# A change to a kernel

A Trainium2 kernel in Tile. Each change is traced through the code before it is run; then its result is given, and at the end why.

## The inputs

From the reference program:

~~~python
D_MODEL = 1024
BATCH = 1
SEQ = 1024
DEPTH = 2
HEAD_DIM = 64
N_HEADS_TOTAL = D_MODEL // HEAD_DIM
N_MEM_HEADS = 4
N_MIX_HEADS = N_HEADS_TOTAL - N_MEM_HEADS
D_MIX = N_MIX_HEADS * HEAD_DIM
D_MEMQ = N_MEM_HEADS * HEAD_DIM
MEM_TOKENS = 256
D_FF = 2816
CONV_WIDTH = 3
ROPE_THETA = 10000.0
Q_BLOCK = 128
DILATED_BRANCHES = ((128, 1), (512, 4), (2048, 16))
N_MIXERS = 2
N_A_LAYERS = (DEPTH + 1) // 2
N_B_LAYERS = DEPTH // 2
FOX_IN = 3 * D_MIX + N_MIX_HEADS + D_MEMQ
DIL_IN = 3 * D_MIX + D_MEMQ
NORM_EPS = 1e-6
NEG = -1e30
kernel_name = 'hybrid_fox_dilated_memory_convffn'
_drawn_inputs = setup_inputs
def setup_inputs(seed: int = 0) -> dict:
    key = jax.random.key(seed)
    ks = jax.random.split(key, 16)
    f32 = jnp.float32
    nrm = lambda k, shape, scale: jax.random.normal(k, shape, f32) * scale
    forget_bias_init = 3.0
    return {
        'x': nrm(ks[0], (BATCH, SEQ, D_MODEL), 1.0),
        'mem': nrm(ks[1], (BATCH, MEM_TOKENS, D_MODEL), 1.0),
        'norm_mix': 1.0 + nrm(ks[2], (DEPTH, D_MODEL), 0.1),
        'norm_mem': 1.0 + nrm(ks[3], (DEPTH, D_MODEL), 0.1),
        'norm_ffn': 1.0 + nrm(ks[4], (DEPTH, D_MODEL), 0.1),
        'w_in_fox': nrm(ks[5], (N_A_LAYERS, D_MODEL, FOX_IN), D_MODEL ** -0.5),
        'b_forget': forget_bias_init + nrm(ks[6], (N_A_LAYERS, N_MIX_HEADS), 0.5),
        'w_in_dil': nrm(ks[7], (N_B_LAYERS, D_MODEL, DIL_IN), D_MODEL ** -0.5),
        'w_mem_kv': nrm(ks[8], (DEPTH, D_MODEL, 2 * D_MEMQ), D_MODEL ** -0.5),
        'w_out': nrm(ks[9], (DEPTH, D_MODEL, D_MODEL), D_MODEL ** -0.5),
        'w_up': nrm(ks[10], (DEPTH, D_MODEL, 2 * D_FF), D_MODEL ** -0.5),
        'conv_w': nrm(ks[11], (DEPTH, CONV_WIDTH, 2 * D_FF), CONV_WIDTH ** -0.5),
        'conv_b': nrm(ks[12], (DEPTH, 2 * D_FF), 0.02),
        'w_down': nrm(ks[13], (DEPTH, D_FF, D_MODEL), D_FF ** -0.5),
        'norm_final': 1.0 + nrm(ks[14], (D_MODEL,), 0.1),
    }
def setup_inputs(seed=0):
    import zlib
    import numpy as np
    out = dict(_drawn_inputs(seed))
    spreads = {}
    factors = {'norm_mem': 4.923, 'conv_b': 2.773}
    for name, (base, spread) in spreads.items():
        noise = np.random.default_rng([zlib.crc32(name.encode()), seed]).standard_normal(out[name].shape)
        drawn = base * np.exp(spread * noise) if base else spread * noise
        out[name] = __import__('jax').numpy.asarray(drawn.astype(out[name].dtype))
    for name, factor in factors.items():
        out[name] = (out[name] * factor).astype(out[name].dtype)
    return out
~~~

## The kernel

This version passes the check below. Parts that the changes do not touch are left out, as marked.

~~~python
import itertools
import concourse.bass as bass
from concourse import mybir
from concourse._compat import with_exitstack
F32 = mybir.dt.float32
R32 = mybir.dt.float32r
BF16 = mybir.dt.bfloat16
AF = mybir.ActivationFunctionType
ALU = mybir.AluOpType
AX = mybir.AxisListType
P = 128
T = 1024
KD = 8
NT = T // P
HT = 512
MT = 256
NMIX = 12
NPAIR = NMIX // 2
FFC = 22
GROUPS = [4, 4, 4, 4, 2, 4]
EPS = 1e-6
WC = 512
BIG = 3.0e38
@with_exitstack
def trunk(ctx, tc, a, out):
    nc = tc.nc
    sb = ctx.enter_context(tc.tile_pool(name="sb", bufs=1))
    pp = ctx.enter_context(tc.tile_pool(name="ps", bufs=1, space=bass.MemoryType.PSUM))
    dram = ctx.enter_context(tc.tile_pool(name="dram", bufs=1, space=bass.MemoryType.DRAM))
    def big(name, dt=R32):
        return sb.tile([P, 8, 2 * P], dt, tag="v", name=name, bufs=3)
    def qk(name, dt=R32):
        return sb.tile([P, T], dt, tag="qk", name=name, bufs=10)
    def ptt(name, shape, dt=R32):
        return sb.tile(shape, dt, tag="pt", name=name, bufs=6)
    def yt(name):
        return sb.tile([P, T], F32, tag="P", name=name, bufs=3)
    def tab(name):
        return sb.tile([P, T], F32, tag="tab", name=name, bufs=3)
    def sqt(name, dt=F32):
        return sb.tile([P, HT], dt, tag="sq", name=name, bufs=5)
    def small(name, w=4, tag="m", bufs=8):
        return sb.tile([P, w], F32, tag=tag, name=name, bufs=bufs)
    PS = pp.tile([P, 8, HT], F32, name="PS")
    BANKS = {"s": (0, 1, 2), "tp": (3, 4), "p": (5, 6), "o": (7,)}
    rot = {}
    busy = set()
    def bank_of(key, ids):
        while True:
            rot[key] = rot.get(key, -1) + 1
            b = ids[rot[key] % len(ids)]
            if b not in busy:
                rot["last"] = b
                return PS[:, b, :]
    def bank(tag):
        return bank_of(tag, BANKS[tag])
    def psp():
        return bank("p")
    ident = sb.tile([P, P], F32, name="ident")
    ones = sb.tile([P, P], F32, name="ones")
    identb = sb.tile([P, P], BF16, name="identb")
    trim = sb.tile([P, P], BF16, name="trim")
    gains = sb.tile([P, 7, KD], F32, name="gains")
    mhalf = sb.tile([P, 4], F32, name="mhalf")
    nc.vector.memset(ones, 1.0)
    nc.vector.memset(mhalf, -0.5)
    warm = small("warm")
    nc.scalar.activation(warm, mhalf, AF.Square)
    nc.scalar.dma_start(gains, a["gains"])
    nc.scalar.dma_start(ident, a["c_ident"])
    nc.scalar.dma_start(identb, a["c_identb"])
    nc.scalar.dma_start(trim, a["c_trim"])
    o_scr = [[dram.tile([P, T], F32, name=f"oscr{l}_{c}") for c in range(KD)] for l in range(2)]
    h_scr = [[dram.tile([P, HT], F32, name=f"hscr{c}_{h}") for h in range(2)] for c in range(KD)]
    hf_scr = [[[dram.tile([P, HT], F32, name=f"hfscr{l}_{c}_{h}") for h in range(2)] for c in range(KD)]
              for l in range(2)]
    g_scr = [[dram.tile([P, T], F32, name=f"gscr{l}_{j}") for j in range(FFC)] for l in range(2)]
    c_scr = dram.tile([NMIX, T], F32, name="cscr")
    def move(dst, src):
        nc.sync.dma_start(dst.bitcast(F32) if dst.dtype == R32 else dst,
                          src.bitcast(F32) if src.dtype == R32 else src)
    def load_w(src, cols=1024, home=None):
        hi = home("whi", [P, 1024]) if home else sb.tile([P, 1024], R32, tag="whi", name="whi", bufs=3)
        lo = home("wlo", [P, 1024]) if home else sb.tile([P, 1024], R32, tag="wlo", name="wlo", bufs=3)
        if isinstance(src, list):
            ends = list(itertools.accumulate(x.shape[-1] for x in src))
            parts = [(x, slice(e - x.shape[-1], e)) for x, e in zip(src, ends)]
        else:
            if len(src.shape) == 3:
                src = src.rearrange("p k n -> p (k n)")
            ws = [slice(c0, min(cols, c0 + WC)) for c0 in range(0, cols, WC)]
            parts = [(src[:, w], w) for w in ws]
        for part, w in parts:
            n = w.stop - w.start
            raw = sb.tile([P, WC], F32, tag="wraw", name="wraw", bufs=4)
            nc.sync.dma_start(raw[:, :n], part)
            nc.scalar.copy(hi[:, w], raw[:, :n])
            nc.gpsimd.tensor_tensor(lo[:, w], raw[:, :n], hi[:, w].bitcast(F32), op=ALU.subtract)
        return hi, lo
    def x_tiles(half):
        return (sb.tile([P, KD, HT], R32, tag=f"xh{half}", name=f"xh{half}"),
                sb.tile([P, KD, HT], R32, tag=f"xl{half}", name=f"xl{half}"))
    def norm_rb(acc, psum, n=4):
        return list(norm_stages(acc, psum, n))[-1]
    def norm_stages(acc, psum, n=4):
        st = psum()
        for t in range(n):
            nc.tensor.matmul(st[:, t:t + 1], lhsT=acc[:, t * P:(t + 1) * P], rhs=ones[:, 0:1], start=True, stop=True)
        ms = small("nms")
        nc.vector.tensor_scalar(ms[:, :n], st[:, :n], 1.0 / T, EPS, op0=ALU.mult, op1=ALU.add)
        rs = small("nrs")
        nc.gpsimd.tensor_tensor(rs[:, :n], ms[:, :n], mhalf[:, :n], op=ALU.pow)
        dg = sqt("dg").rearrange("p (n q) -> p n q", n=4)
        nc.vector.tensor_tensor(dg[:, :n, :], ident.unsqueeze(1).to_broadcast([P, n, P]),
                                rs[:, :n].unsqueeze(2).to_broadcast([P, n, P]), op=ALU.mult)
        yield None
        rb = psum()
        nc.tensor.matmul(rb[:, :n * P], lhsT=ones, rhs=dg[:, :n, :], start=True, stop=True)
        yield rb
    def square_acc(acc, h, first, sq=None):
        w = h.shape[-1]
        if first:
            nc.scalar.activation(acc[:, :w], h, AF.Square)
            return
        sq = (sq or sqt)("sq")
        nc.scalar.activation(sq[:, :w], h, AF.Square)
        nc.vector.tensor_tensor(acc[:, :w], acc[:, :w], sq[:, :w], op=ALU.add)
    def norm_split(h_k, rb, gi, hi, lo):
        for k in range(KD):
            w = h_k(k).shape[-1]
            xn = sqt("xn")
            nc.vector.scalar_tensor_tensor(xn[:, :w], h_k(k), gains[:, gi, k:k + 1], rb[:, :w],
                                           op0=ALU.mult, op1=ALU.mult)
            nc.scalar.copy(hi(k), xn[:, :w])
            eng = nc.gpsimd if k % 2 else nc.vector
            eng.tensor_tensor(lo(k), xn[:, :w], hi(k).bitcast(F32), op=ALU.subtract)
    def mm3g(ps, whi, wlo, xhi, xlo, nk, cost=0, first=True, last=True):
        b = rot.get("last")
        busy.add(b)
        for k in range(nk):
            nc.tensor.matmul(ps, lhsT=whi(k), rhs=xhi(k), start=(first and k == 0), stop=False)
            nc.tensor.matmul(ps, lhsT=whi(k), rhs=xlo(k), start=False, stop=False)
            nc.tensor.matmul(ps, lhsT=wlo(k), rhs=xhi(k), start=False, stop=(last and k == nk - 1))
            yield 3 * cost
        busy.discard(b)
    def run(g):
        for _ in g:
            pass
    def mm3(*args):
        run(mm3g(*args))
    def cols(w, n=P):
        return lambda k: w[:, k * n:(k + 1) * n]
    def put_v(dst, ps):
        s = ps.rearrange("p (h d) -> p h d", h=2)
        f = dst.rearrange("p h (s d) -> p (h s) d", s=2)
        dh = f[:, 0::3, :]
        nc.scalar.copy(dh, s)
        nc.vector.tensor_tensor(f[:, 1:3, :], s, dh.bitcast(F32), op=ALU.subtract)
    def mem_norm(l):
        four = lambda t: t.rearrange("p (k t) -> p k t", k=4)
        mh = [four(qk(f"mh{i}") if l == 0 else ptt(f"mh{i}", [P, T])) for i in range(2)]
        ml = [four(sb.tile([P, T], R32, tag="tab", name=f"ml{i}", bufs=3)) for i in range(2)]
        macc = sqt("macc")
        def rows(k):
            t = sqt("mT").rearrange("p (k t) -> p k t", k=2)
            nc.sync.dma_start(t, a["memT"][:, k:k + 2, :])
            return t
        for k in range(0, KD, 2):
            t = rows(k)
            for x in range(2):
                square_acc(macc, t[:, x, :], k + x == 0)
        yield
        for rb in norm_stages(macc, psp, 2):
            yield
        mhk, mlk = (lambda k: mh[k // 4][:, k % 4, :]), (lambda k: ml[k // 4][:, k % 4, :])
        for k in range(0, KD, 2):
            t = rows(k)
            for x in range(2):
                nc.vector.scalar_tensor_tensor(t[:, x, :], t[:, x, :], gains[:, 3 * l + 1, k + x:k + x + 1], rb[:, :MT],
                                               op0=ALU.mult, op1=ALU.mult)
            hi, lo = (m[k // 4][:, k % 4:k % 4 + 2, :] for m in (mh, ml))
            nc.scalar.copy(hi, t)
            (nc.gpsimd if k % 4 else nc.vector).tensor_tensor(lo, t, hi.bitcast(F32), op=ALU.subtract)
        MEM[l] = mhk, mlk
    def mem_kv(l, mhk, mlk, kms, vm):
        for c in range(2):
            hi, lo = load_w(a["wkm"][l, c])
            ps = psp()
            mm3(ps[:, :MT], cols(hi), cols(lo), mhk, mlk, KD)
            t = sqt("kmn", R32).rearrange("p (x t) -> p x t", x=2)
            nc.scalar.copy(t[:, 0, :], ps[:, :MT])
            nc.vector.tensor_tensor(t[:, 1, :], ps[:, :MT], t[:, 0, :].bitcast(F32), op=ALU.subtract)
            for half in range(2):
                src = t[half * 64:half * 64 + 64, :, :]
                move(kms[c][0:64, :, half, :], src)
                move(kms[c][64:128, :, half, :], src)
            yield
        ps = [bank("s") for _ in range(2)]
        for i in range(2):
            hi, lo = load_w(a["wvm"][l, i])
            for t in range(2):
                ts_ = slice(t * P, (t + 1) * P)
                mm3(ps[t][:, :256], lambda k: mhk(4 * i + k)[:, ts_], lambda k: mlk(4 * i + k)[:, ts_],
                    cols(hi, 256), cols(lo, 256), 4, 0, i == 0, i == 1)
            yield
        for t in range(2):
            for pr in range(2):
                put_v(vm[:, t, 2 * pr:2 * pr + 2, :], ps[t][:, pr * P:(pr + 1) * P])
    X = [None, None]
    MEM = {}
    NEXT = []
    O = {}
    H = {}
    HC = {}
    PART = {}
    KORD = list(range(NPAIR - 2)) + [NPAIR, NPAIR + 1, NPAIR - 2, NPAIR - 1]
    def h_tiles(half):
        if half == 0:
            t = [big("h0", F32).rearrange("p a b -> p (a b)").rearrange("p (n t) -> p n t", n=4) for _ in range(2)]
            H[0] = lambda n: t[n // 4][:, n % 4, :]
            HC[0] = lambda c: t[c // 2][:, 2 * (c % 2):2 * (c % 2) + 2, :]
        else:
            t = big("h1", F32).rearrange("p a b -> p (a b)").rearrange("p (n t) -> p n t", n=4)
            u = [yt("h1").rearrange("p (n t) -> p n t", n=2) for _ in range(2)]
            H[1] = lambda n: t[:, n, :] if n < 4 else u[n // 2 - 2][:, n % 2, :]
            HC[1] = lambda c: t[:, 2 * c:2 * c + 2, :] if c < 2 else u[c - 2]
    def load_h(l, n, half, dst=None):
        nc.sync.dma_start((dst or H[half])(n), a["xT"][:, n, half * HT:half * HT + HT] if l == 0 else h_scr[n][half])
    def load_o(l, half):
        if (l, half) in O:
            return O[l, half]
        oh, ol = O[l, half] = x_tiles(half)
        for c in KORD[:-1]:
            raw = sqt("oraw")
            nc.sync.dma_start(raw, o_scr[l][c][:, half * HT:half * HT + HT])
            nc.scalar.copy(oh[:, c, :], raw)
            nc.gpsimd.tensor_tensor(ol[:, c, :], raw, oh[:, c, :].bitcast(F32), op=ALU.subtract)
        return oh, ol
    def residual(ps, n, half, src=None):
        nc.vector.tensor_tensor(H[half](n), (src or H[half])(n), ps, op=ALU.add)
    def x_split(half, rb, gi):
        X[half] = x_tiles(half)
        xh, xl = X[half]
        norm_split(H[half], rb, gi, lambda k: xh[:, k, :], lambda k: xl[:, k, :])
    def out_rest(l, half, acc, psum, order):
        oh, ol = O[l, half]
        late = None
        whole = [n for kind, n in order if kind == "c"]
        ws = {whole[0]: load_w(a["wo"][l, whole[0]])}
        wl = load_w(a["wol"][l])
        yield
        for i, (kind, n) in enumerate(order):
            if kind == "f":
                hi, lo, ks = *wl, [(NPAIR - 1, n)]
            else:
                m = whole.index(n) + 1
# ... lines 257 to 272 left out
    TS = {}
    def t_tile(i):
        if i < 4:
            t = sb.tile([P, 2, 4, HT], R32, tag=("xh0", "xl0", "xh1", "xl1")[i], name=f"t{i}")
            TS[i] = lambda x, c: t[:, x, 2 * c:2 * c + 2, :]
        else:
            us = []
            for u in range(4):
                tag, n = (("qk", 10), (("whi", "wlo")[u % 2], 3), (("whi", "wlo", "tab", "tab")[u], 3))[i - 4]
                us.append(sb.tile([P, T], R32, tag=tag, name=f"t{i}", bufs=n).rearrange("p (k t) -> p k t", k=2))
            TS[i] = lambda x, c: us[2 * x + c]
        return TS[i]
    def t_k(i, x):
        return lambda k: TS[i](x, k // 2)[:, k % 2, :]
    def quarter(r, h, c):
        return HC[h](2 * r + c)
    SUM = {}
    def t_sum(i, c, a0, a1, op, dst=None):
        SUM[i, c] = yt("tsum").rearrange("p (k t) -> p k t", k=2) if dst is None else dst
        nc.vector.tensor_tensor(SUM[i, c], a0, a1, op=op)
    def t_cast(i, c):
        t = TS[i] if i in TS else t_tile(i)
        nc.scalar.copy(t(0, c), SUM[i, c])
    def t_rest(i, c):
        nc.vector.tensor_tensor(TS[i](1, c), SUM[i, c], TS[i](0, c).bitcast(F32), op=ALU.subtract)
    def norm_in_place(l, half, rb, order):
        for k in order:
            nc.vector.scalar_tensor_tensor(H[half](k), H[half](k), gains[:, 3 * l + 2, k:k + 1], rb,
                                           op0=ALU.mult, op1=ALU.mult)
    RB = {}
    def up_x0(l):
        TS.clear()
        for c in range(2):
            norm_in_place(l, 0, RB[l], (2 * c, 2 * c + 1))
            SUM[0, c] = quarter(0, 0, c)
            t_cast(0, c)
        yield
        for c in range(2):
            t_rest(0, c)
            yield
        norm_in_place(l, 0, RB[l], (4, 5))
        for c in range(2):
            t_sum(1, c, quarter(1, 0, c), quarter(0, 0, c), ALU.subtract)
            t_cast(1, c)
            if c == 0:
                norm_in_place(l, 0, RB[l], (6, 7))
            yield
            t_rest(1, c)
            yield
    def attention_phase(l):
        with tc.manual_schedule(engines={mybir.EngineType.PE}):
            if l == 0:
                z = small("z", NT * NMIX, "z", 1).rearrange("p (t h) -> p t h", t=NT)
                bfb = small("bfb", NMIX, "bfb", 1)
                nc.scalar.dma_start(bfb, a["bf"])
            vts = {}
            def proj_v(g):
                wf = (l == 0 and g == 0)
                n = 268 if wf else 256
                kb = 3 if wf else 4
                hl, tiles = [], []
                def half_of(half):
                    if half == 0:
                        if wf:
                            hl.extend(load_w(a["wvf"][:, 3 * i:min(3 * i + 3, KD), :], cols=n * min(3, KD - 3 * i))
                                      for i in range(3))
                        else:
                            hl.extend(load_w(a[f"wv{l}"][g, i]) for i in range(2))
                        tiles.extend(big("vt").rearrange("p t (h d) -> p t h d", h=2) for _ in range(2))
                        vts[2 * g], vts[2 * g + 1] = tiles
                    xh, xl = X[half]
                    for tt in range(4):
                        t = 4 * half + tt
                        ts_ = slice(tt * P, tt * P + P)
                        ps = psp()
                        yield from mm3g(ps[:, :n], lambda k: xh[:, k, ts_], lambda k: xl[:, k, ts_],
                                        lambda k: hl[k // kb][0][:, (k % kb) * n:(k % kb) * n + n],
                                        lambda k: hl[k // kb][1][:, (k % kb) * n:(k % kb) * n + n], KD, 113)
                        if wf:
                            nc.vector.tensor_tensor(z[:, t, :], ps[:, 256:268], bfb, op=ALU.add)
                        for pr in range(2):
                            put_v(tiles[pr][:, t, :, :], ps[:, pr * P:(pr + 1) * P])
                return half_of(0), half_of(1)
            def proj_fm(hl, half, rope):
                hi, lo = hl
                hs = slice(half * HT, half * HT + HT)
                xh, xl = X[half]
                ps = psp()
                yield from mm3g(ps, cols(hi), cols(lo), lambda k: xh[:, k, :], lambda k: xl[:, k, :], KD, 216)
                if not rope:
                    return ps, nc.vector
                q, qr, qs = sqt("ropeq"), sqt("roper"), sqt("ropeqs")
                nc.scalar.copy(qr, ps)
                nc.vector.tensor_tensor(q, ps, ropec[:, hs], op=ALU.mult)
                for b in range(4):
                    nc.sync.dma_start(qs[32 * b:32 * b + 32, :], qr[32 * (b ^ 1):32 * (b ^ 1) + 32, :])
                nc.gpsimd.tensor_tensor(qs, qs, ropes[:, hs], op=ALU.mult)
                nc.vector.tensor_tensor(q, q, qs, op=ALU.add)
                return q, nc.gpsimd
            def proj_q(wi, half, dst, rope):
                if half == 0:
                    dst["w" + str(wi)] = load_w(a[f"wq{l}"][wi])
                    dst["q"] = qk("qa"), qk("qb")
                src, eng = yield from proj_fm(dst["w" + str(wi)], half, rope)
                hs = slice(half * HT, half * HT + HT)
                for i, t in enumerate(dst["q"]):
                    r, o = slice(64 * i, 64 * i + 64), slice(64 - 64 * i, 128 - 64 * i)
                    nc.scalar.copy(t[r, hs], src[r, :])
                    eng.tensor_tensor(t[o, hs], src[r, :], t[r, hs].bitcast(F32), op=ALU.subtract)
            def proj_k(wi, half, dst, rope):
                if half == 0:
                    dst["w" + str(wi)] = load_w(a[f"wq{l}"][wi])
                    dst["k"], dst["kl"] = (qk("ka"), qk("kb")), (qk("kla"), qk("klb"))
                src, eng = yield from proj_fm(dst["w" + str(wi)], half, rope)
                hs = slice(half * HT, half * HT + HT)
                for i, (t, u) in enumerate(zip(dst["k"], dst["kl"])):
                    r, o = slice(64 * i, 64 * i + 64), slice(64 - 64 * i, 128 - 64 * i)
                    nc.scalar.copy(t[r, hs], src[r, :])
                    move(t[o, hs], t[r, hs])
                    eng.tensor_tensor(u[r, hs], src[r, :], t[r, hs].bitcast(F32), op=ALU.subtract)
                    move(u[o, hs], u[r, hs])
            ops = {p: {} for p in range(NPAIR)}
            def pair_q(p, half):
                return proj_q(2 + 2 * p, half, ops[p], l == 1)
            def pair_k(p, half):
                return proj_k(3 + 2 * p, half, ops[p], l == 1)
            def scores(y, m, qst, kst, klt, i, nk, bias, tri):
                qs = slice(i * P, (i + 1) * P)
                npc = (nk + HT - 1) // HT
                for pc in range(npc):
                    c0, c1 = pc * HT, min(nk, pc * HT + HT)
                    s = bank("s")
                    mask = tri and pc == npc - 1
                    sw = s[:, :c1 - c0]
                    nc.tensor.matmul(sw, lhsT=qst[:, qs], rhs=kst[:, c0:c1], start=True, stop=False)
                    nc.tensor.matmul(sw, lhsT=qst[:, qs], rhs=klt[:, c0:c1], start=False, stop=not mask)
                    if mask:
                        nc.tensor.matmul(s[:, c1 - c0 - P:c1 - c0], lhsT=identb, rhs=trim, start=False, stop=True)
# ... lines 411 to 418 left out
            def transpose_p(y, j0, nj, ph, pl):
                tp = bank("tp").rearrange("p (j q) -> p j q", j=4)
                for jj in range(nj):
                    j = j0 + jj
                    nc.tensor.transpose(tp[:, jj, :], y[:, j * P:(j + 1) * P], ident)
                nc.scalar.copy(ph, tp[:, :nj, :])
                nc.vector.tensor_tensor(pl, tp[:, :nj, :], ph.bitcast(F32), op=ALU.subtract)
            def fold(o, odd, c, half):
                rows = slice(64, 128) if odd else slice(0, 64)
                other = slice(0, 64) if odd else slice(64, 128)
                t = sqt("fold")
                nc.scalar.copy(t[rows, :], o[other, :])
                nc.vector.tensor_tensor(t[rows, :], o[rows, :], t[rows, :], op=ALU.add)
                if c == NPAIR - 1:
                    oh, ol = load_o(l, half)
                    nc.scalar.copy(oh[rows, c, :], t[rows, :])
                    nc.vector.tensor_tensor(ol[rows, c, :], t[rows, :], oh[rows, c, :].bitcast(F32), op=ALU.subtract)
                    return
                nc.sync.dma_start(o_scr[l][c][rows, half * HT:half * HT + HT], t[rows, :])
            def new_m():
                return small("m")
            def mem_attn(qms, kms, vm, fill):
                ys, pts = {}, {}
                seq = [(c, hh, i) for c in range(2) for hh in range(2) for i in range(NT // 2)]
                D = 1
                for s in range(len(seq) + D + 1):
# ... lines 445 to 486 left out
                    fill.go(.3)
            def out_part(half, rows):
                oh, ol = load_o(l, half)
                if half == 0:
# ... lines 491 to 503 left out
            def out_last():
                acc = sqt("acc")
                order = [("c", 6)] + [("f", n) for n in range(6)] + [("c", 7)]
                yield from out_rest(l, 0, acc, lambda: bank_of("fin", (0, 1, 2)), order)
                for rb in norm_stages(acc, psp):
                    if rb is not None:
                        RB[l] = rb
                    yield
            def forget():
# ... lines 513 to 530 left out
                for half in range(2):
                    ps = psp()
                    nt = 4 * half + 4
                    for t in range(nt):
                        c0 = max(t * P - half * HT, 0)
                        g0 = half * HT + c0 - t * P
                        nc.tensor.matmul(ps[:NMIX, c0:HT], lhsT=lf[:, t * NMIX:(t + 1) * NMIX],
                                         rhs=cu[:, g0:g0 + HT - c0], start=(t == 0), stop=(t == nt - 1))
                    nc.scalar.copy(crow[:NMIX, half * HT:half * HT + HT], ps[:NMIX, :])
                nc.sync.dma_start(c_scr, crow[:NMIX, :])
            class Fill:
                def __init__(self):
                    self.q, self.now, self.credit, self.rate = [], 0, 0.0, 0.0
                def add(self, gen, cst, dl, early=-1000, name=None):
                    self.q.append([gen, cst, dl, early, name])
                def at(self, now):
                    self.now, cum, self.rate = now, 0.0, 0.0
                    for it in self.q:
                        if it[3] > now:
                            break
                        cum += it[1]
                        self.rate = max(self.rate, cum / max(it[2] - now, 0.5))
                    self.credit = min(self.credit, 0.0)
                def go(self, frac):
                    self.credit += self.rate * frac
                    while self.credit > 0 and self.q and self.q[0][3] <= self.now:
                        self.step()
                def step(self):
                    cst = next(self.q[0][0], None)
                    if cst is None:
                        self.q.pop(0)
                    else:
                        self.credit -= cst
                        self.q[0][1] -= cst
                def need(self, name):
                    while any(it[4] == name for it in self.q):
                        self.step()
                def drain(self):
                    while self.q:
                        self.step()
            def x_load(half):
                hs = slice(half * HT, half * HT + HT)
                xs = []
                for k in range(0, KD, 2):
                    t = yt("xT") if half and k < 4 else ptt("xT", [P, T], F32)
                    t = t.rearrange("p (k t) -> p k t", k=2)
                    xs.append(t)
                    for kk in range(2):
                        nc.sync.dma_start(t[:, kk, :], a["xT"][:, k + kk, hs])
                return xs
            def x_norm(half, xs):
                acc = sqt("xacc")
                for k in range(KD):
                    square_acc(acc, xs[k // 2][:, k % 2, :], k == 0,
                               lambda name: sb.tile([P, HT], F32, tag="v", name=name, bufs=3))
                yield
                for rb in norm_stages(acc, psp):
                    yield
                X[half] = x_tiles(half)
                xh, xl = X[half]
                norm_split(lambda k: xs[k // 2][:, k % 2, :], rb, 0, lambda k: xh[:, k, :], lambda k: xl[:, k, :])
            none = iter(())
            xn = [none, none]
            if l == 0:
                run(mem_norm(0))
                xn[0] = x_norm(0, x_load(0))
                next(xn[0])
            vk = big("vk").rearrange("p a b -> p (a b)")
            km = yt("km").bitcast(R32)
            kms = [k.rearrange("p (x h t) -> p x h t", x=2, h=2) for k in (vk[:, T:], km)]
            vm = vk[:, :T].rearrange("p (t h d) -> p t h d", t=2, h=4)
            nx = NEXT[0] if l else none
            for i, _ in enumerate(mem_kv(l, *MEM[l], kms, vm)):
                if i:
                    next(xn[0], None)
                next(nx, None)
            run(nx)
            qmd = [{}, {}]
            for half in range(2):
                if l == 0 and half == 0:
                    xn[1] = x_norm(1, x_load(1))
                    next(xn[1])
                for c in range(2):
                    run(proj_q(c, half, qmd[c], False))
                    next(xn[1], None)
                run(xn[1])
            qms = [d["q"] for d in qmd]
            if l == 1:
                ropec, ropes, toep = tab("ropec"), tab("ropes"), tab("toep")
                nc.sync.dma_start(ropec, a["c_ropec"])
                nc.sync.dma_start(ropes, a["c_ropes"])
                nc.sync.dma_start(toep, a["c_toep"])
            fill = Fill()
            QK, V, OP = 24 * 216, 96 * 113, 21 * 216
            v0 = proj_v(0)
# ... lines 626 to 635 left out
            else:
# ... lines 637 to 640 left out
                fill.add(v0[1], V, 6, name=("vb", 0))
            mem_attn(qms, kms, vm, fill)
            while len(fill.q) > l:
                fill.step()
# ... lines 645 to 656 left out
            fill.add(out_part(1, 4), 4 * OP, 98, 84, "o1")
            seq = [(p, hh, i) for p in range(NPAIR) for hh in range(2) for i in range(NT)]
            st = {}
            D = 2
            def emit_s(s):
# ... lines 662 to 675 left out
            def emit_t(s):
                p, hh, i = seq[s]
                y = st.pop(("y", s))
                iw = slice((i % 2) * P, (i % 2 + 1) * P)
                for jb in range(i // 4 + 1):
                    key = ("pt", s // 2, jb)
                    if key not in st:
                        st[key] = (ptt("pth", [P, 4, MT]), ptt("ptl", [P, 4, MT]))
                    ph, pl = st[key]
                    nj = min(4, i + 1 - 4 * jb)
                    transpose_p(y, 4 * jb, nj, ph[:, :nj, iw], pl[:, :nj, iw])
# ... lines 687 to 702 left out
            LAST = len(seq) - 5 + D + 1
# ... lines 704 to 740 left out
    def qk_set(name, shape):
        return qk(name)
    def ffn_phase(l):
        with tc.manual_schedule(engines={mybir.EngineType.PE}):
            ffn(l)
    def ffn(l):
        ALL = (5, 6, 7, 0, 3, 1, 4, 2)
        TURN = (4, 5, 6, 7, 0, 1, 2, 3)
        cw = small("cw", 2 * FFC * 4, "cw", 1).rearrange("p (c j) -> p c j", j=4)
        nc.sync.dma_start(cw, a["cw"][:, l])
        V, G = nc.vector, nc.gpsimd
        A, R = {}, {}
        sets = itertools.cycle([ptt] * 3 + [qk_set] * 3)
        two = lambda t: t.rearrange("p (q n) -> p q n", q=2)
        def w_set():
            home = next(sets)
            return two(home("ahi", [P, 1024])), two(home("alo", [P, 1024]))
        def w_raw(j):
            if j < 2:
                r0, r1 = two(tab("araw")), two(tab("araw"))
            else:
                r = big("araw", F32).rearrange("p a b -> p (a b)").rearrange("p (q n) -> p q n", q=4)
                r0, r1 = r[:, 0:2, :], r[:, 2:4, :]
            for t, m, r in ((r0[:, 0, :], 1, 1), (r1[:, 0, :], 1, 0), (r0[:, 1, :], 0, 0), (r1[:, 1, :], 0, 1)):
                nc.sync.dma_start(t, a["wu"][l, 2 * j + m, :, r * WC:r * WC + WC])
            R[j] = r0, r1
            A[j] = {}
        def w_split(j, part, eng):
            src, (hi, lo), ms = R[j, part]
            nc.scalar.copy(hi, src)
            eng.tensor_tensor(lo, src, hi.bitcast(F32), op=ALU.subtract)
        def w_alpha(j):
            r0, r1 = R[j]
            s = two(yt("asum") if j == 1 else tab("asum"))
            V.tensor_tensor(s, r0, r1, op=ALU.add)
            h, lo = w_set()
            A[j][2], A[j][5] = ((h[:, i, :], lo[:, i, :]) for i in range(2))
            return s, h, lo
        def w_beta(j):
            h, lo = w_set()
            A[j][4], A[j][3] = ((h[:, i, :], lo[:, i, :]) for i in range(2))
            return R[j][0], h, lo
        def w_delta(j):
            r0, r1 = R[j]
            for i in range(2):
                V.tensor_tensor(r1[:, i, :], r1[:, i, :], r0[:, 1 - i, :], op=ALU.subtract)
            h, lo = w_set()
            A[j][6], A[j][7] = ((h[:, i, :], lo[:, i, :]) for i in range(2))
            return r1, h, lo
        def w_gamma(j):
            r0, _ = R[j]
            V.tensor_tensor(r0[:, 1, :], r0[:, 1, :], r0[:, 0, :], op=ALU.add)
            h, lo = (sb.tile([P, WC], R32, tag="wraw", name="adia", bufs=4) for _ in range(2))
            A[j][1] = h, lo
            return r0[:, 1, :], h, lo
        def cast(o):
            nc.scalar.copy(o[1], o[0])
        def rest(o, eng):
            eng.tensor_tensor(o[2], o[0], o[1].bitcast(F32), op=ALU.subtract)
        def prep(j, fs, eng):
            for f in fs:
                o = f(j)
                cast(o)
                rest(o, eng)
        XI = {2: 0, 4: 1, 3: 2, 5: 3, 1: 4, 6: 5, 7: 6}
        S = {}
        def product(j, m, b):
            w, x = A[j][m], XI[m]
            mm3(PS[:, b, :], cols(w[0]), cols(w[1]), t_k(x, 0), t_k(x, 1), 4)
            S[j, m] = PS[:, b, :]
        def s_copy(j, m):
            S[j, "s", m] = sqt("s")
            nc.scalar.copy(S[j, "s", m], S[j, m])
        def s_diff(j):
            S[j, "d"] = sqt("d")
            G.tensor_tensor(S[j, "d"], S[j, "s", 3], S[j, "s", 2], op=ALU.subtract)
        def s_e(j):
            V.tensor_tensor(S[j, "d"], S[j, 1], S[j, "d"], op=ALU.add)
        def u21(j):
            V.tensor_tensor(S[j, 4], S[j, 4], S[j, "s", 2], op=ALU.add)
        def u12(j):
            V.tensor_tensor(S[j, 5], S[j, 5], S[j, "s", 3], op=ALU.add)
        def u22(j):
            V.tensor_tensor(S[j, 6], S[j, 6], S[j, "d"], op=ALU.add)
        def g_1(j):
            V.tensor_tensor(S[j, "s", 2], S[j, 4], S[j, "d"], op=ALU.add)
        def g_2(j):
            V.tensor_tensor(S[j, "s", 2], S[j, "s", 2], S[j, 5], op=ALU.subtract)
        def u11(j):
            V.tensor_tensor(S[j, 7], S[j, 7], S[j, "s", 2], op=ALU.add)
        CV = {}
        def conv_a(j, s, b):
            u = PS[:, b + 2 - 2 * s:b + 4 - 2 * s, :].rearrange("p a t -> p (a t)")
            w = lambda i: cw[:, 2 * j + s, i:i + 1]
            t = yt("cv")
            CV[j, s] = t, u, w
            nc.scalar.activation(t, u, AF.Identity, bias=w(3), scale=w(2))
        def conv_d(j, s, d):
            t, u, w = CV[j, s]
            V.scalar_tensor_tensor(t[:, d:], u[:, :T - d], w(2 - d), t[:, d:], op0=ALU.mult, op1=ALU.add)
        def silu(j):
            t = CV[j, 1][0]
            nc.scalar.activation(t, t, AF.Silu)
        def gated(j):
            v, g = CV[j, 0][0], CV[j, 1][0]
            G.tensor_tensor(v, v, g, op=ALU.mult)
            nc.sync.dma_start(g_scr[l][j], v)
        def whole(j, b):
            conv_a(j, 1, b)
            conv_d(j, 1, 1)
            conv_d(j, 1, 2)
            silu(j)
            conv_a(j, 0, b)
            conv_d(j, 0, 1)
            conv_d(j, 0, 2)
            gated(j)
        def s_less(j):
            S[j, "d"] = S[j, "s", 2]
            G.tensor_tensor(S[j, "d"], S[j, "s", 3], S[j, "s", 2], op=ALU.subtract)
        def g_0(j):
            S[j, "s", 2] = S[j, "s", 3]
        acc = sqt("acc")
# ... lines 863 to 1070 left out
        def g_split(k, half, t):
            raw = sqt("graw")
            nc.sync.dma_start(raw, g_scr[l][k][:, half * HT:half * HT + HT])
            nc.scalar.copy(t[:, 0, :], raw)
            nc.vector.tensor_tensor(t[:, 1, :], raw, t[:, 0, :].bitcast(F32), op=ALU.subtract)
            return t
        g1 = []
        def g1_tile(k):
            if k < 8:
                if k % 4 == 0:
                    g1.append(sb.tile([P, 4, 2, HT], R32, tag=("xh1", "xl1")[k // 4], name="g1"))
                return g1[k // 4][:, k % 4, :, :]
            two = lambda t: t.rearrange("p (x t) -> p x t", x=2)
            if k < 18:
                return two(qk("g1"))
            return two(sb.tile([P, T], R32, tag=("whi", "wlo")[k % 2], name="g1", bufs=3))
# ... lines 1087 to 1089 left out
        for gi, G in enumerate(GROUPS):
            b0, nb = base[gi], 8 // G
            gt = sb.tile([P, 4, 2, HT], R32, tag=("xh0", "xl0")[gi % 2], name="g0")
            for k in range(G):
                g_split(b0 + k, 0, gt[:, k, :, :])
            for b in range(G):
                hi, lo = load_w(a["wd"][l, b0 + b], home=ptt)
                for i in range(nb * G):
                    n, k = b * nb + i // G, i % G
                    w = slice(i * P, i * P + P)
                    first, end = (gi == 0 and k == 0), (gi == len(GROUPS) - 1 and k == G - 1)
                    nc.tensor.matmul(bks[n], lhsT=hi[:, w], rhs=gt[:, k, 0, :], start=first, stop=False)
                    nc.tensor.matmul(bks[n], lhsT=hi[:, w], rhs=gt[:, k, 1, :], start=False, stop=False)
                    nc.tensor.matmul(bks[n], lhsT=lo[:, w], rhs=gt[:, k, 0, :], start=False, stop=end)
            for k in range(G):
                G1.append(g_split(b0 + k, 1, g1_tile(b0 + k)))
            if gi == 4:
                h_tiles(0)
                for n in range(KD):
                    nc.sync.dma_start(H[0](n), hf_scr[l][n][0])
        def finish(n, half, ps, acc):
            residual(ps, n, half)
            square_acc(acc, H[half](n), n == 0)
            if l == 0:
                nc.sync.dma_start(h_scr[n][half], H[half](n))
        def after(half, acc):
            for rb in norm_stages(acc, psp if half else lambda: bank_of("after", (2, 3))):
                yield
            if l == 0:
                x_split(half, rb, 3)
                return
            for k in range(KD):
                nc.vector.scalar_tensor_tensor(H[half](k), H[half](k), gains[:, 6, k:k + 1], rb, op0=ALU.mult, op1=ALU.mult)
                nc.sync.dma_start(out[:, k, half * HT:half * HT + HT], H[half](k))
        acc = sqt("acc")
        for n in range(KD):
            finish(n, 0, bks[n], acc)
        nx = after(0, acc)
        acc = sqt("acc")
        mn = mem_norm(1) if l == 0 else iter(())
        rot["turn"] = -1
        for n in range(KD):
            ps = bank_of("turn", TURN)
            open_ = rot["last"]
            busy.add(open_)
            for b in range(0, len(GROUPS), 2):
                src = []
                for gi in (b, b + 1):
                    G = GROUPS[gi]
                    o = (n % (8 // G)) * G * P
                    src.append(a["wd"][l, base[gi] + n // (8 // G), :, o:o + G * P])
                hi, lo = load_w(src, home=ptt)
                for k in range(GROUPS[b] + GROUPS[b + 1]):
                    e = base[b] + k
                    w, g = slice(k * P, k * P + P), G1[e]
                    nc.tensor.matmul(ps, lhsT=hi[:, w], rhs=g[:, 0, :], start=(e == 0), stop=False)
                    nc.tensor.matmul(ps, lhsT=hi[:, w], rhs=g[:, 1, :], start=False, stop=False)
                    nc.tensor.matmul(ps, lhsT=lo[:, w], rhs=g[:, 0, :], start=False, stop=(e == FFC - 1))
                if (n, b) in ((0, 4), (1, 0), (1, 2)):
                    next(nx, None)
                if (n, b) in ((2, 4), (4, 2), (5, 0), (5, 2)):
                    next(mn, None)
                if (n, b) == (0, 0):
                    h_tiles(1)
                    for i in range(KD):
                        nc.sync.dma_start(H[1](i), hf_scr[l][i][1])
            busy.discard(open_)
            finish(n, 1, ps, acc)
        nx = after(1, acc)
        if l == 0:
            NEXT.append(nx)
        else:
            run(nx)
    for l in range(2):
        attention_phase(l)
        ffn_phase(l)
def _layouts(i):
# ... lines 1167 to 1170 left out
    def fm(w, n):
        return w.reshape(KD, P, n, P).transpose(2, 1, 0, 3).reshape(n, P, KD * P)
    def nat(w):
        n = w.shape[1]
        return w.reshape(2, 4, P, n).transpose(0, 2, 1, 3).reshape(2, P, 4 * n)
    r = {}
    r["xT"] = c(f["x"][0].T.reshape(KD, P, T).transpose(1, 0, 2))
    r["memT"] = c(f["mem"][0].T.reshape(KD, P, MT).transpose(1, 0, 2))
    for l, w in ((0, f["w_in_fox"][0]), (1, f["w_in_dil"][0])):
        q, k, v, qm = w[:, 0:768], w[:, 768:1536], w[:, 1536:2304], w[:, -256:]
# ... lines 1181 to 1187 left out
    kv = f["w_mem_kv"]
    r["wkm"] = c(np.stack([fm(kv[l][:, :256], 2) for l in range(2)], 0))
    r["wvm"] = c(np.stack([nat(kv[l][:, 256:]) for l in range(2)], 0))
    r["wo"] = c(np.stack([fm(f["w_out"][l], 8) for l in range(2)], 0))
# ... lines 1192 to 1226 left out
def kernel(**inputs):
# ... lines 1228 to 1233 left out
    for name, v in _layouts(inputs).items():
        arrays[f"in_{name}"] = v
        args[name] = nc.dram_tensor(f"in_{name}", v.shape, mybir.dt.from_np(v.dtype), kind="ExternalInput").ap()
    out = nc.dram_tensor("out_0", (P, KD, T), F32, kind="ExternalOutput").ap()
# ... lines 1238 to 1243 left out
~~~

## The check

Each version is built for the chip and then run in the instruction-level simulator with its race detector on. The run must end, and the outputs must be finite and agree with the reference within bounds. A version can fail by a data race, a semaphore race, a deadlock, NaN or inf, wrong values, a read of memory that it has not written, or a refusal by the build. The simulator fills memory that was never written with NaN and refuses most reads of bytes that still belong to an earlier tile. Tile gives a tile its slot at its first write; tiles of one tag take their slots in the order in which the code first writes them, while other ready work may be reordered; a deadlock over slots is found when the kernel is built.

## Change 1, to the kernel above

~~~diff
--- before.py
+++ after.py
@@ -100,15 +100,13 @@
     def x_tiles(half):
         return (sb.tile([P, KD, HT], R32, tag=f"xh{half}", name=f"xh{half}"),
                 sb.tile([P, KD, HT], R32, tag=f"xl{half}", name=f"xl{half}"))
-    def norm_rb(acc, psum, n=4):
-        return list(norm_stages(acc, psum, n))[-1]
-    def norm_stages(acc, psum, n=4):
+    def norm_stages(acc, psum, n=4, keep=None):
         st = psum()
         for t in range(n):
             nc.tensor.matmul(st[:, t:t + 1], lhsT=acc[:, t * P:(t + 1) * P], rhs=ones[:, 0:1], start=True, stop=True)
         ms = small("nms")
         nc.vector.tensor_scalar(ms[:, :n], st[:, :n], 1.0 / T, EPS, op0=ALU.mult, op1=ALU.add)
-        rs = small("nrs")
+        rs = keep if keep is not None else small("nrs")
         nc.gpsimd.tensor_tensor(rs[:, :n], ms[:, :n], mhalf[:, :n], op=ALU.pow)
         dg = sqt("dg").rearrange("p (n q) -> p n q", n=4)
         nc.vector.tensor_tensor(dg[:, :n, :], ident.unsqueeze(1).to_broadcast([P, n, P]),
@@ -150,51 +148,59 @@
         run(mm3g(*args))
     def cols(w, n=P):
         return lambda k: w[:, k * n:(k + 1) * n]
-    def put_v(dst, ps):
+    def put_v(dst, ps, scale=None):
         s = ps.rearrange("p (h d) -> p h d", h=2)
         f = dst.rearrange("p h (s d) -> p (h s) d", s=2)
         dh = f[:, 0::3, :]
-        nc.scalar.copy(dh, s)
-        nc.vector.tensor_tensor(f[:, 1:3, :], s, dh.bitcast(F32), op=ALU.subtract)
-    def mem_norm(l):
+        if scale is None:
+            nc.scalar.copy(dh, s)
+            nc.vector.tensor_tensor(f[:, 1:3, :], s, dh.bitcast(F32), op=ALU.subtract)
+        else:
+            nc.scalar.activation(dh, s, AF.Identity, scale=scale)
+            nc.vector.scalar_tensor_tensor(f[:, 1:3, :], s, scale, dh.bitcast(F32), op0=ALU.mult, op1=ALU.subtract)
+    def gain_split(h, g, hi, lo, eng):
+        nc.scalar.activation(hi, h, AF.Identity, scale=g)
+        eng.scalar_tensor_tensor(lo, h, g, hi.bitcast(F32), op0=ALU.mult, op1=ALU.subtract)
+    rbm = sb.tile([P, MT], F32, name="rbm")
+    rsm = small("rsm", 2, "rsm", 1)
+    def mem_rows():
+        ts = []
+        for k in range(0, KD, 2):
+            t = sqt("mT").rearrange("p (k t) -> p k t", k=2)
+            nc.sync.dma_start(t, a["memT"][:, k:k + 2, :])
+            ts.append(t)
+        return ts
+    def mem_split(l, ts):
         four = lambda t: t.rearrange("p (k t) -> p k t", k=4)
         mh = [four(qk(f"mh{i}") if l == 0 else ptt(f"mh{i}", [P, T])) for i in range(2)]
         ml = [four(sb.tile([P, T], R32, tag="tab", name=f"ml{i}", bufs=3)) for i in range(2)]
-        macc = sqt("macc")
-        def rows(k):
-            t = sqt("mT").rearrange("p (k t) -> p k t", k=2)
-            nc.sync.dma_start(t, a["memT"][:, k:k + 2, :])
-            return t
-        for k in range(0, KD, 2):
-            t = rows(k)
-            for x in range(2):
-                square_acc(macc, t[:, x, :], k + x == 0)
-        yield
-        for rb in norm_stages(macc, psp, 2):
+        mhk, mlk = (lambda k: mh[k // 4][:, k % 4, :]), (lambda k: ml[k // 4][:, k % 4, :])
+        for k in range(KD):
+            gain_split(ts[k // 2][:, k % 2, :], gains[:, 3 * l + 1, k:k + 1], mhk(k), mlk(k), nc.vector)
+        MEM[l] = mhk, mlk
+    def mem_stats(ts):
+        macc = sb.tile([P, HT], F32, tag="v", name="macc", bufs=3)
+        for k in range(KD):
+            square_acc(macc[:, :MT], ts[k // 2][:, k % 2, :], k == 0,
+                       lambda name: sb.tile([P, HT], F32, tag="v", name=name, bufs=3))
+        for rb in norm_stages(macc, psp, 2, rsm):
             yield
-        mhk, mlk = (lambda k: mh[k // 4][:, k % 4, :]), (lambda k: ml[k // 4][:, k % 4, :])
-        for k in range(0, KD, 2):
-            t = rows(k)
-            for x in range(2):
-                nc.vector.scalar_tensor_tensor(t[:, x, :], t[:, x, :], gains[:, 3 * l + 1, k + x:k + x + 1], rb[:, :MT],
-                                               op0=ALU.mult, op1=ALU.mult)
-            hi, lo = (m[k // 4][:, k % 4:k % 4 + 2, :] for m in (mh, ml))
-            nc.scalar.copy(hi, t)
-            (nc.gpsimd if k % 4 else nc.vector).tensor_tensor(lo, t, hi.bitcast(F32), op=ALU.subtract)
-        MEM[l] = mhk, mlk
-    def mem_kv(l, mhk, mlk, kms, vm):
+        nc.scalar.copy(rbm, rb[:, :MT])
+    def mem_kv(l, mhk, mlk, kms, vm, wk=None):
         for c in range(2):
-            hi, lo = load_w(a["wkm"][l, c])
+            hi, lo = wk[c] if wk else load_w(a["wkm"][l, c])
             ps = psp()
             mm3(ps[:, :MT], cols(hi), cols(lo), mhk, mlk, KD)
+            yield
+            f = sqt("kmf")[:, :MT]
             t = sqt("kmn", R32).rearrange("p (x t) -> p x t", x=2)
-            nc.scalar.copy(t[:, 0, :], ps[:, :MT])
-            nc.vector.tensor_tensor(t[:, 1, :], ps[:, :MT], t[:, 0, :].bitcast(F32), op=ALU.subtract)
+            nc.vector.tensor_tensor(f, ps[:, :MT], rbm, op=ALU.mult)
+            nc.scalar.copy(t[:, 0, :], f)
+            nc.vector.tensor_tensor(t[:, 1, :], f, t[:, 0, :].bitcast(F32), op=ALU.subtract)
             for half in range(2):
                 src = t[half * 64:half * 64 + 64, :, :]
                 move(kms[c][0:64, :, half, :], src)
                 move(kms[c][64:128, :, half, :], src)
-            yield
         ps = [bank("s") for _ in range(2)]
         for i in range(2):
             hi, lo = load_w(a["wvm"][l, i])
@@ -205,7 +211,7 @@
             yield
         for t in range(2):
             for pr in range(2):
-                put_v(vm[:, t, 2 * pr:2 * pr + 2, :], ps[t][:, pr * P:(pr + 1) * P])
+                put_v(vm[:, t, 2 * pr:2 * pr + 2, :], ps[t][:, pr * P:(pr + 1) * P], rsm[:, t:t + 1])
     X = [None, None]
     MEM = {}
     NEXT = []
@@ -323,6 +329,8 @@
         with tc.manual_schedule(engines={mybir.EngineType.PE}):
             if l == 0:
                 z = small("z", NT * NMIX, "z", 1).rearrange("p (t h) -> p t h", t=NT)
+                rsx = small("rsx", NT, "rsx", 1)
+                rbx = tab("rbx")
                 bfb = small("bfb", NMIX, "bfb", 1)
                 nc.scalar.dma_start(bfb, a["bf"])
             vts = {}
@@ -349,9 +357,10 @@
                                         lambda k: hl[k // kb][0][:, (k % kb) * n:(k % kb) * n + n],
                                         lambda k: hl[k // kb][1][:, (k % kb) * n:(k % kb) * n + n], KD, 113)
                         if wf:
-                            nc.vector.tensor_tensor(z[:, t, :], ps[:, 256:268], bfb, op=ALU.add)
+                            nc.vector.scalar_tensor_tensor(z[:, t, :], ps[:, 256:268], rsx[:, t:t + 1], bfb,
+                                                           op0=ALU.mult, op1=ALU.add)
                         for pr in range(2):
-                            put_v(tiles[pr][:, t, :, :], ps[:, pr * P:(pr + 1) * P])
+                            put_v(tiles[pr][:, t, :, :], ps[:, pr * P:(pr + 1) * P], None if l else rsx[:, t:t + 1])
                 return half_of(0), half_of(1)
             def proj_fm(hl, half, rope):
                 hi, lo = hl
@@ -359,6 +368,10 @@
                 xh, xl = X[half]
                 ps = psp()
                 yield from mm3g(ps, cols(hi), cols(lo), lambda k: xh[:, k, :], lambda k: xl[:, k, :], KD, 216)
+                if l == 0:
+                    q = sqt("qs")
+                    nc.vector.tensor_tensor(q, ps, rbx[:, hs], op=ALU.mult)
+                    return q, nc.gpsimd
                 if not rope:
                     return ps, nc.vector
                 q, qr, qs = sqt("ropeq"), sqt("roper"), sqt("ropeqs")
@@ -578,42 +591,58 @@
                     for kk in range(2):
                         nc.sync.dma_start(t[:, kk, :], a["xT"][:, k + kk, hs])
                 return xs
-            def x_norm(half, xs):
-                acc = sqt("xacc")
+            def x_gain(half, xs):
+                X[half] = x_tiles(half)
+                xh, xl = X[half]
+                for k in range(KD):
+                    gain_split(xs[k // 2][:, k % 2, :], gains[:, 0, k:k + 1], xh[:, k, :], xl[:, k, :],
+                               nc.vector)
+            def x_stats(half, xs):
+                acc = sb.tile([P, HT], F32, tag="v", name="xacc", bufs=3)
                 for k in range(KD):
                     square_acc(acc, xs[k // 2][:, k % 2, :], k == 0,
                                lambda name: sb.tile([P, HT], F32, tag="v", name=name, bufs=3))
-                yield
-                for rb in norm_stages(acc, psp):
+                for rb in norm_stages(acc, psp, 4, rsx[:, 4 * half:4 * half + 4]):
                     yield
-                X[half] = x_tiles(half)
-                xh, xl = X[half]
-                norm_split(lambda k: xs[k // 2][:, k % 2, :], rb, 0, lambda k: xh[:, k, :], lambda k: xl[:, k, :])
+                nc.scalar.copy(rbx[:, half * HT:half * HT + HT], rb)
             none = iter(())
-            xn = [none, none]
+            st, wk = [none, none], None
             if l == 0:
-                run(mem_norm(0))
-                xn[0] = x_norm(0, x_load(0))
-                next(xn[0])
+                mt = mem_rows()
+                wk = [load_w(a["wkm"][l, c]) for c in range(2)]
+                xs = [x_load(0), None]
+                mem_split(0, mt)
+                ms = mem_stats(mt)
+                next(ms)
             vk = big("vk").rearrange("p a b -> p (a b)")
             km = yt("km").bitcast(R32)
             kms = [k.rearrange("p (x h t) -> p x h t", x=2, h=2) for k in (vk[:, T:], km)]
             vm = vk[:, :T].rearrange("p (t h d) -> p t h d", t=2, h=4)
             nx = NEXT[0] if l else none
-            for i, _ in enumerate(mem_kv(l, *MEM[l], kms, vm)):
-                if i:
-                    next(xn[0], None)
+            for i, _ in enumerate(mem_kv(l, *MEM[l], kms, vm, wk)):
+                if l == 0:
+                    if i == 0:
+                        run(ms)
+                        x_gain(0, xs[0])
+                    elif i == 1:
+                        st[0] = x_stats(0, xs[0])
+                        next(st[0])
+                    elif i == 2:
+                        xs[1] = x_load(1)
                 next(nx, None)
             run(nx)
             qmd = [{}, {}]
             for half in range(2):
-                if l == 0 and half == 0:
-                    xn[1] = x_norm(1, x_load(1))
-                    next(xn[1])
                 for c in range(2):
-                    run(proj_q(c, half, qmd[c], False))
-                    next(xn[1], None)
-                run(xn[1])
+                    g = proj_q(c, half, qmd[c], False)
+                    if l == 0 and half == 0 and c == 0:
+                        for _ in range(KD):
+                            next(g)
+                        run(st[0])
+                        x_gain(1, xs[1])
+                        st[1] = x_stats(1, xs[1])
+                    run(g)
+                    next(st[1], None)
             qms = [d["q"] for d in qmd]
             if l == 1:
                 ropec, ropes, toep = tab("ropec"), tab("ropes"), tab("toep")
@@ -1126,7 +1155,7 @@
             finish(n, 0, bks[n], acc)
         nx = after(0, acc)
         acc = sqt("acc")
-        mn = mem_norm(1) if l == 0 else iter(())
+        mt = []
         rot["turn"] = -1
         for n in range(KD):
             ps = bank_of("turn", TURN)
@@ -1147,8 +1176,10 @@
                     nc.tensor.matmul(ps, lhsT=lo[:, w], rhs=g[:, 0, :], start=False, stop=(e == FFC - 1))
                 if (n, b) in ((0, 4), (1, 0), (1, 2)):
                     next(nx, None)
-                if (n, b) in ((2, 4), (4, 2), (5, 0), (5, 2)):
-                    next(mn, None)
+                if l == 0 and (n, b) == (2, 4):
+                    mt = mem_rows()
+                if l == 0 and (n, b) == (5, 0):
+                    mem_split(1, mt)
                 if (n, b) == (0, 0):
                     h_tiles(1)
                     for i in range(KD):
~~~

### Trace

1. Hunks in diff order.
 - `norm_stages` gains `keep`, which replaces the "nrs" small tile. `norm_rb` is gone.
 - `put_v` gains `scale`. `gain_split`, `rbm` and `rsm` are new.
 - `mem_norm` becomes `mem_rows` (four "sq" tiles), `mem_split` (qk or pt, plus tab) and `mem_stats` (tag "v", psp banks).
 - `mem_kv` takes `wk`, yields right after each K product, and multiplies by `rbm`. V takes `rsm[:, t:t+1]`.
 - Attention for l == 0 gets `rsx` [P,8] and `rbx` (tag "tab", [P,1024]). z and V scale by `rsx`. `proj_fm` multiplies by `rbx[:, hs]`.
 - `x_norm` becomes `x_gain` and `x_stats`, and the calling loops are rewritten.
 - The FFN calls `mem_rows` at (2,4) and `mem_split` at (5,0).

2. Is the algebra kept? The row factor 1/rms belongs to a token, so it commutes with the projection. K and Q are [feature, token] and need a free-axis factor (`rbm`, `rbx`). V and z are [token, feature] and need a partition factor. `st[:, t:t+1]` comes from `lhsT=acc[:, t*P:(t+1)*P]`, so partition p of column t is token t*128+p. `rsm[:, t:t+1]` and `rsx[:, t:t+1]` with t = 4*half+tt match it. Layer 1 uses the same memory rows with another gain, so its statistics are unchanged. The algebra holds.

3. Are the operands legal? `scalar_tensor_tensor` on nc.vector takes one PSUM tensor (s or ps) and the other from SBUF; the Trainium skill's PSUM page limits VectorE to one tensor input from PSUM, and that is kept. The [P,1] scales are SBUF fp32. In `proj_fm`, q is an SBUF tile, so returning nc.gpsimd puts no PSUM operand on GpSimd. Legal.

4. Memory statistics in layer 0: who writes `rbm` before `f = ps * rbm`? `next(ms)` does the squares, st, rs and dg, and stops at the `None` yield. `mem_kv` yields after the c=0 product. At i == 0, `run(ms)` issues the rb matmul and then `nc.scalar.copy(rbm, rb[:, :MT])`. Only then does the generator resume and read `rbm`. `rsm` is written in stage one. Closed by `run(ms)`.

5. Do the psp banks clash? Draws from (5, 6): st of ms 5, K c=0 6, rb 5, K c=1 6, st of x half 0 5, q(0,0) 6. The KD calls of `next(g)` stop at the eighth `yield 3 * cost`, before `busy.discard(b)`, so bank 6 stays busy. The rb of `run(st[0])` takes 5. q's bank is not overwritten before it is read. Closed by `if b not in busy`.

6. Who writes `rbx[:, 0:512]` before `proj_q(0, 0)` reads it? All 24 matmuls of g are issued, then `run(st[0])` finishes the generator, including `nc.scalar.copy(rbx[:, half * HT:half * HT + HT], rb)`. `run(g)` then reaches the multiply. The first half is in order.

7. Who writes `rbx[:, 512:1024]` before its first read? `x_stats` is
 `for rb in norm_stages(...): yield` followed by the copy. `norm_stages` yields twice: `None`, then `rb`. The copy is therefore issued by the third `next`, not the second. Calls on `st[1]`:
 - half 0, c 0: `run(g)`, then next number 1: squares, st, `rsx[:, 4:8]`, dg; stops at None.
 - half 0, c 1: `run(g)`, then next number 2: rb matmul; stops with rb.
 - half 1, c 0: `run(g)` comes first. `proj_fm` has hs = 512:1024 and issues `nc.vector.tensor_tensor(q, ps, rbx[:, hs], op=ALU.mult)`. Only afterwards does next number 3 issue the copy to `rbx[:, 512:1024]`.
 
8. Does another line close this? The former `run(xn[1])` after the c loop of half 0 is removed and nothing stands in its place. `run(st[0])` concerns half 0 only, and its copy covers columns 0 to 511. The special branch needs `half == 0 and c == 0`. `rbx` is a fresh tile created by `tab("rbx")`, with no memset. The read thus precedes the only write of these bytes in trace order. Dependencies follow trace order, so the later copy becomes a write after the read, and no schedule can put it first.

9. What do those bytes hold? The printed "tab" tiles before `rbx` are ml0 and ml1, two of three slots. If `rbx` takes the third slot, its second half is memory never written, filled with NaN. If it takes a freed ml slot, the bytes belong to an earlier tile and the read is refused. Either way it is a read of bytes that this tile never received. In the first case NaN would also spread into the memory queries.

10. Space and slots elsewhere. "v": macc plus rotating sq, then vk, xacc and sq fit three. "pt": x_load(0) takes four, x_load(1) two, six in all. "P": two plus km, three.
 FFN half 1: acc plus four mT fill the five "sq" slots at (2,4), and finish(2) needs another before `mem_split` at (5,0). Could this deadlock? The mT readers need pt and tab slots. The pt slots are freed by PE matmuls for n = 3 and 4, which do not read any "sq" tile; the eight banks in `TURN` are distinct for each n. The ACT and DVE work of `mem_split` becomes ready and may be reordered ahead of the blocked square. No cycle is shown, though the stretch is tight.

11. Does `rbx` crowd later tab users in layer 0? `forget` and `emit_s` are left out, so their tab use cannot be judged.

12. Weighing: the read of `rbx[:, 512:1024]` in half 1, c 0, is certain on every schedule and is met early, in the first attention phase. A slot deadlock in the FFN is only a possibility and has no cycle in printed lines. The same fault might be reported as NaN, but its direct form is a read of unwritten or foreign bytes. The forecast is a failure by reading memory that was not written.

Verdict before the run: it reads memory that it has not written, or goes out of bounds (chance of passing: 4 in 100).

### Result

The version read memory that it had not written, or went out of bounds.

~~~text
RuntimeError: Attempt to read data for sbuf tensor rbx_193 (id: 17) accessed memory that's uninitialized
~~~

## Trying a fix

Step 7 found it: `rbx_193` in the message is the tile `rbx`, whose columns 512 to 1023 `proj_fm` reads before the third `next` on `st[1]` issues their copy. The repair must finish `st[1]` before half 1, where step 8 misses `run(xn[1])`.

~~~diff
--- before.py
+++ after.py
@@ -644,4 +644,5 @@
                     run(g)
                     next(st[1], None)
+                run(st[1])
             qms = [d["q"] for d in qmd]
             if l == 1:
~~~

The added `run(st[1])` issues the second-half copy into `rbx` before the first projection of half 1; on its second pass, and in layer 1, the iterator is spent and nothing happens. No tile or bank draw is added. The slot deadlock weighed in step 10 would have stopped the build, which this version got past. Wrong values or a later fault, hidden by the early stop, remain the risk, since many lines are left out. Chance of passing: 88 in 100.

The patched version passed the check.

The pass confirms that finishing `st[1]` before half 1 closes the read, and the check finds no second fault behind the early stop; the patched version was not run on a chip. The patch cures the fault: it issues the copy that the projection needs, and no more order than that. Nothing of the change is given up. After the added line the `next(st[1], None)` of half 1 does nothing.

## Why change 1 failed

The deciding rule comes from the code: a generator's body runs only as far as it is resumed, and the dependencies follow that issue order. Before the change the norm's factor was not applied after the projection, and `run(xn[1])` finished the norm of half 1 within half 0. A chip would be harmed (not run): the first query projection of tokens 512 to 1023 would be scaled by whatever the slot held.

The trace in hindsight. Step 7 decided it by counting resumptions against the two yields of `norm_stages`, and step 8 showed that no other line writes the second half in time. Both hold.

Step 9 left two cases open; the message says that the bytes were uninitialized for `rbx`. The run stopped at the read, so NaN in the queries was not reached.

Step 10's possible "sq" deadlock is settled by the patched version, which keeps `mem_rows()` at (2, 4) and `mem_split(1, mt)` at (5, 0) and builds. Step 11 rested on the left-out `forget` and `emit_s`; the patched version keeps `rbx` under `tab` and passes, so that doubt falls too.

To carry over. When a generator stepped by `next` writes bytes that code outside it reads, count the resumptions needed to reach that write, a write after the last `yield` included, and compare them with those issued before the first read of those bytes. Look for a closing `run` that the edit removed.
